# A change to a kernel

A Trainium2 kernel in Tile for eight cores. Each change is traced through the code before it is run; then its result is given, and at the end why.

## The inputs

From the reference program:

~~~python
D_MODEL = 1024
BATCH = 1
SEQ = 256
DEPTH = 2
CHUNK = 64
N_A_LAYERS = DEPTH // 2
N_B_LAYERS = DEPTH - N_A_LAYERS
M_HEADS = 4
M_QK_DIM = D_MODEL // (2 * M_HEADS)
M_V_DIM = D_MODEL // M_HEADS
M_QK_WIDTH = M_HEADS * M_QK_DIM
M_V_WIDTH = M_HEADS * M_V_DIM
M_IN_WIDTH = 2 * M_QK_WIDTH + 2 * M_V_WIDTH + 2 * M_HEADS
GATE_SOFTCAP = 15.0
MH_NORM_EPS = 1e-6
A_HEADS = 16
A_KV_HEADS = 4
A_HEAD_DIM = D_MODEL // A_HEADS
A_GROUP = A_HEADS // A_KV_HEADS
A_KV_WIDTH = A_KV_HEADS * A_HEAD_DIM
WINDOW = 128
WINDOW_CHUNKS = WINDOW // CHUNK
ROPE_THETA = 10000.0
N_EXPERTS = 16
N_GROUPS = 4
EXPERTS_PER_GROUP = N_EXPERTS // N_GROUPS
TOP_K = 2
D_FF_EXPERT = D_MODEL // 2
DN_ALPHA = (2.0 * DEPTH) ** 0.25
DN_BETA = (8.0 * DEPTH) ** -0.25
LN_EPS = 1e-5
kernel_name = 'yoco_mlstm_swa_sink_grouped_moe_deepnorm'
~~~

The reference program's inputs, by name, type and shape, before any split over the cores:

~~~text
x: bfloat16 [1, 256, 1024]
w_in_a: bfloat16 [1, 1024, 3080]
b_gates_a: bfloat16 [1, 8]
mh_norm_a: bfloat16 [1, 1024]
w_out_a: bfloat16 [1, 1024, 1024]
w_kv_shared: bfloat16 [1024, 512]
w_q_b: bfloat16 [1, 1024, 1024]
sinks_b: bfloat16 [1, 16]
w_out_b: bfloat16 [1, 1024, 1024]
w_router: bfloat16 [1024, 16]
b_router: bfloat16 [16]
w_gu: bfloat16 [2, 16, 1024, 1024]
w_down: bfloat16 [2, 16, 512, 1024]
ln_g: bfloat16 [2, 2, 1024]
ln_b: bfloat16 [2, 2, 1024]
~~~

## The kernel

This version passes the check below.

~~~python
import numpy as np
import ml_dtypes
import concourse.bass as bass
import concourse.tile as tile
from concourse import mybir
from contextlib import ExitStack
BF = mybir.dt.bfloat16
F32 = mybir.dt.float32
ALU = mybir.AluOpType
ACT = mybir.ActivationFunctionType
AX = mybir.AxisListType
ENG = mybir.EngineType
GROUPS = [list(range(8))]
C8 = ("core_a", "core_b", "hbm")
ALPHA = float(4.0 ** 0.25)
BIG = 1.0e30
def input_shard_spec():
    return {
        "mh_norm_a": (None, C8),
        "w_gu": (None, C8, None, None),
        "w_down": (None, C8, None, None),
        "w_q_b": (None, None, C8),
    }
def _consts():
    p = np.arange(128)
    blk = ((p[:, None] % 32) == (p[None, :] % 32)).astype(np.float32) / 1024.0
    iota1 = np.broadcast_to(np.arange(1, 65, dtype=np.float32)[None, :], (128, 64))
    pick = np.zeros((128, 2, 32), np.float32)
    for t in range(2):
        pick[p, t, t * 16 + p % 16] = 1.0
    cb = np.concatenate([blk, iota1, pick.reshape(128, 64)], axis=1)
    inv = 10000.0 ** (-np.arange(0, 64, 2, dtype=np.float32) / 64.0)
    ang = np.arange(256, dtype=np.float32)[:, None] * inv[None, :].astype(np.float32)
    c, s = np.cos(ang), np.sin(ang)
    tab = np.concatenate([c, -s, s], axis=1).astype(np.float32).reshape(2, 128, 96).transpose(1, 0, 2)
    return np.ascontiguousarray(cb).astype(ml_dtypes.bfloat16), np.ascontiguousarray(tab)
def bc(ap, axis, n):
    a = ap.unsqueeze(axis)
    shape = list(a.shape)
    shape[axis] = n
    return a.to_broadcast(shape)
def kernel(tc, ins, outs):
    nc = tc.nc
    V, S, G, T, SP = nc.vector, nc.scalar, nc.gpsimd, nc.tensor, nc.sync
    out = outs[0]
    cb_np, tab_np = _consts()
    cb_d = nc.inline_tensor(cb_np, name="cb_d")
    tab_d = nc.inline_tensor(tab_np, name="tab_d")
    pid = nc.partition_id()
    hid = pid // 2
    par = pid % 2
    def after(dma, inst):
        tc.add_manual_dep(dma.ins, inst.ins.name,
                          mybir.DependencyInfo(mybir.DependencyClass.Sync, mybir.DependencyReason.DATA),
                          reason="load pacing")
    with ExitStack() as es:
        es.enter_context(tc.manual_schedule())
        cpool = es.enter_context(tc.sbuf_pool(name="const", bufs=1))
        wpool = es.enter_context(tc.sbuf_pool(name="wts", bufs=1))
        ap_ = es.enter_context(tc.sbuf_pool(name="act", bufs=1))
        mp = es.enter_context(tc.sbuf_pool(name="moe", bufs=1))
        pp = es.enter_context(tc.psum_pool(name="ps", bufs=1))
        yr = ap_.tile([128, 8, 2, 32], BF, name="yr")
        orr = ap_.tile([128, 8, 32], BF, name="orr")
        hr = ap_.tile([128, 8, 256], BF, name="hr")
        ar = ap_.tile([128, 8, 256], BF, name="ar")
        gk_ = [ap_.tile([128, 2, 2], BF, name=f"gk{l}") for l in range(2)]
        mk_ = [ap_.tile([128, 2, 2], BF, name=f"mk{l}") for l in range(2)]
        zr = cpool.tile([128, 256], F32, name="zr")
        V.memset(zr[:], 0.0)
        wz = zr[:].bitcast(BF)
        epsln = cpool.tile([128, 1], F32, name="epsln")
        V.memset(epsln[:], 1e-5)
        onesb = cpool.tile([128, 128], BF, name="onesb")
        V.memset(onesb[:], 1.0)
        tri2 = cpool.tile([128, 2, 128], BF, name="tri2")
        identb, trib = tri2[:, 0, :], tri2[:, 1, :]
        for out_, op_ in ((identb, ALU.is_equal), (trib, ALU.is_ge)):
            G.affine_select(out_, onesb[:], [[1, 128]], op_, 0.0, base=0, channel_multiplier=-1)
        sel4 = cpool.tile([4, 128], BF, name="sel4")
        for base_, mult_, step_ in ((0, -32, 1), (31, 32, -1)):
            G.affine_select(sel4[:], onesb[0:4, :] if step_ > 0 else sel4[:], [[step_, 128]], ALU.is_ge, 0.0, base=base_,
                            channel_multiplier=mult_)
        id512 = cpool.tile([128, 128], BF, name="id512")
        neg512 = cpool.tile([1, 4], BF, name="neg512")
        recv = [yr, hr, orr, ar] + gk_ + mk_
        cc = es.enter_context(tc.collective(replica_groups=GROUPS, shared_outs=[t[:] for t in recv], sems=16))
        free_sems = list(cc.sems)
        def exchange(dst_ap, src_ap, **kw):
            sem = free_sems.pop(0)
            cc.remote_dma_broadcast_einops(dst_ap, src_ap, remote_sem=sem, **kw)
            cc.wait_inc(sem, 16, acquire=[dst_ap])
        def ps(tag, shape, dt=F32):
            return pp.tile(shape, dt, tag=tag, name="ps_" + tag)
        def warm(n, tag, first=None):
            t_ = ps(tag, [128, 512]) if n else None
            if first is not None:
                T.matmul(t_[:, 0:256], wz[:, 0:128], first, start=True, stop=True)
            for _ in range(n):
                T.matmul(t_[:], wz[:, 0:128], wz, start=True, stop=True)
        def act_set(i):
            S.add_instruction(mybir.InstLoadActFuncSet(act_func_set_id=i, name=nc.get_next_instruction_name(),
                                                       engine=ENG.Activation, ins=[], outs=[]))
        sa_cm = tc.sbuf_pool(name="sa", bufs=1)
        sa = sa_cm.__enter__()
        x_d = ins["x"][0]
        xs = sa.tile([128, 2, 1024], BF, name="xs", tag="xs")
        CB = cpool.tile([128, 256], BF, name="CB")
        CF = cpool.tile([128, 640], F32, name="CF")
        win_d = ins["w_in_a"][0].rearrange("(a p) n -> p a n", p=128)
        wq_a = sa.tile([128, 8, 128], BF, name="wq_a")
        wk_a = sa.tile([128, 8, 128], BF, name="wk_a")
        wv_a = sa.tile([128, 8, 256], BF, name="wv_a")
        wo_a = sa.tile([128, 8, 128], BF, name="wo_a")
        wg8 = cpool.tile([128, 8, 8], BF, name="wg8")
        bg8 = cpool.tile([1, 8], BF, name="bg8")
        gnv = cpool.tile([128, 1], BF, name="gnv")
        xo = ap_.tile([128, 256], BF, name="xo")
        brb = cpool.tile([128, 16], BF, name="brb")
        brb2 = cpool.tile([128, 4, 2, 4], BF, name="brb2")
        wrb = cpool.tile([128, 8, 16], BF, name="wrb")
        dum = cpool.tile([1, 1], F32, name="dum")
        lngb = cpool.tile([128, 2, 4, 256], BF, name="lngb")
        lng, lnb = lngb[:, 0], lngb[:, 1]
        lnc = cpool.tile([4, 2, 4, 256], BF, name="lnc")
        lnq = cpool.tile([128, 2, 8], BF, name="lnq")
        bW = cpool.tile([128, 2, 16], F32, name="bW")
        wrf = cpool.tile([128, 8, 16], F32, name="wrf")
        ropet = cpool.tile([128, 2, 96], F32, name="ropet")
        snk16 = cpool.tile([128, 16], BF, name="snk16")
        snk = cpool.tile([1, 2], BF, name="snk")
        id8 = cpool.tile([128, 128], BF, name="id8")
        negrow = cpool.tile([1, 64], BF, name="negrow")
        Vw = ap_.tile([128, 4, 64], BF, name="Vw")
        def preload(f):
            S.activation(dum[:], epsln[0:1, :], f)
        def ln_rows(idx, tag):
            pln = ps(tag, [128, 2, 256])
            T.matmul(pln[:], sel4[:], lnc[:, :, idx, :], start=True, stop=True)
            return lambda: S.copy(lngb[:, :, idx, :], pln[:])
        SP.dma_start(out=xs[:, 0, :], in_=x_d[0:128, :])
        S.dma_start(out=xs[:, 1, :], in_=x_d[128:256, :])
        S.dma_start(out=wg8[:], in_=win_d[:, :, 3072:3080])
        S.dma_start(out=bg8[:], in_=ins["b_gates_a"][0:1, :])
        for i, d_ in enumerate((ins["ln_g"], ins["ln_b"])):
            G.dma_start(out=lnc[:, i], in_=d_[:, :, :].rearrange("l k (g c) -> g (l k) c", g=4))
        G.dma_start(out=lnq[:], in_=ins["ln_b"][:, 0, :].rearrange("l (q j) -> q l j", j=8))
        G.dma_start(out=wrb[:], in_=ins["w_router"][:, :].rearrange("(q j) n -> q j n", j=8))
        G.dma_start(out=brb[:], in_=ins["b_router"][:].unsqueeze(0).to_broadcast([128, 16]))
        act_set(6)
        SP.dma_start(out=wq_a[:], in_=win_d[:, :, bass.ds(hid * 128, 128)])
        SP.dma_start(out=CB[:], in_=cb_d[:, :])
        SP.dma_start(out=wk_a[:], in_=win_d[:, :, bass.ds(hid * 128 + 512, 128)])
        SP.dma_start(out=wv_a[:], in_=win_d[:, :, bass.ds(hid * 256 + 1024, 256)])
        SP.dma_start(out=wo_a[:], in_=win_d[:, :, bass.ds(pid * 128 + 2048, 128)])
        SP.dma_start(out=gnv[:], in_=ins["mh_norm_a"][0, :].unsqueeze(1))
        SP.dma_start(out=xo[:], in_=x_d[bass.ds(pid * 32, 32), :].rearrange("t (g c) -> g t c", g=4))
        woa = wpool.tile([128, 8, 1024], BF, name="woa", tag="wo")
        woa_d = ins["w_out_a"][0].rearrange("(a p) n -> p a n", p=128)
        for i in range(4):
            SP.dma_start(out=woa[:, 2 * i:2 * i + 2, :], in_=woa_d[:, 2 * i:2 * i + 2, :])
        wgu = [wpool.tile([128, 2, 8, 1024], BF, name=f"wgu{l}") for l in range(2)]
        wdn = [wpool.tile([128, 2, 4, 1024], BF, name=f"wdn{l}") for l in range(2)]
        def gu_piece(l, k, n=2):
            e, i = k // 8, k % 8
            src = ins["w_gu"][l, e].rearrange("(a p) n -> p a n", p=128)
            return SP.dma_start(out=wgu[l][:, e, i:i + n, :], in_=src[:, i:i + n, :])
        def dn_piece(l, k, f=slice(0, 4)):
            e, q = k % 2, k // 2
            src = ins["w_down"][l, e].rearrange("(a p) n -> p a n", p=128)
            return SP.dma_start(out=wdn[l][:, e, f, q * 256:q * 256 + 256], in_=src[:, f, q * 256:q * 256 + 256])
        gu_piece(0, 0)
        gu_piece(0, 2, 1)
        blkb, iota1 = CB[:, 0:128], CB[:, 128:192]
        pick = CB[:, 192:256].rearrange("p (t m) -> p t m", t=2)
        identf, trif, blkf, mbig, onesf = (CF[:, i * 128:(i + 1) * 128] for i in range(5))
        ones256 = cpool.tile([128, 1], BF, name="ones256")
        V.memset(ones256[:], 1.0 / 256.0)
        V.memset(onesf, 1.0)
        m15 = cpool.tile([128, 1], F32, name="m15")
        V.memset(m15[:], -15.0)
        leps = cpool.tile([128, 1], F32, name="leps")
        V.memset(leps[:], float(np.log(1e-6)))
        G.tensor_copy(identf, identb)
        G.tensor_copy(trif, trib)
        G.tensor_scalar(mbig, trib, -BIG, BIG, ALU.mult, ALU.add)
        G.tensor_copy(blkf, blkb)
        gnf = cpool.tile([128, 1], F32, name="gnf")
        G.memset(Vw[:, 0, :], 0.0)
        G.memset(negrow[:], -BIG)
        G.memset(neg512[:], -512.0)
        G.tensor_scalar(id512[:], identb, 512.0, None, ALU.mult)
        G.tensor_scalar(id8[:], identb, 0.125, None, ALU.mult)
        G.tensor_copy(gnf[:], gnv[:])
        r2x = ap_.tile([128, 2, 256], BF, name="r2", tag="r2")
        xa = sa.tile([128, 256], F32, name="xa")
        G.tensor_scalar(xa[:], xo[:], ALPHA, None, ALU.mult)
        G.tensor_copy(r2x[:, 0, :], xa[:])
        G.tensor_tensor(r2x[:, 1, :], xa[:], r2x[:, 0, :], ALU.subtract)
        warm(8, "b7")
        xT = sa.tile([128, 8, 256], BF, name="xT")
        for i in range(2):
            pt = [ps(f"b{2 * i + hf}", [128, 4, 128], BF) for hf in range(2)]
            for a in range(8):
                T.transpose(pt[a // 4][:, a % 4, :], xs[:, i, a * 128:(a + 1) * 128], identb)
            V.tensor_copy(xT[:, 0:4, i * 128:(i + 1) * 128], pt[0][:])
            S.copy(xT[:, 4:8, i * 128:(i + 1) * 128], pt[1][:])
        warm(1, "b7")
        pg = ps("b4", [128, 2, 8])
        for i in range(2):
            T.matmul(pg[:, i, :], onesb[0:1, :], bg8[:], start=True, stop=False)
            for a in range(8):
                T.matmul(pg[:, i, :], xT[:, a, i * 128:(i + 1) * 128], wg8[:, a, :], start=False, stop=a == 7)
        r4 = sa.tile([128, 2, 2, 1], F32, name="r4")
        S.activation(r4[:], pg[:].rearrange("p i (f h) -> p i f h", f=2)[:, :, :, bass.ds(hid, 1)], ACT.Exp,
                     scale=2.0 / 15.0)
        V.tensor_scalar(r4[:], r4[:], 1.0, None, ALU.add)
        V.reciprocal(r4[:], r4[:])
        r2g = r4[:].rearrange("p i f h -> p i (f h)")
        lf = sa.tile([128, 2], F32, name="lf")
        S.activation(lf[:], r2g[:, :, 1], ACT.Exp, scale=30.0, bias=m15[:, 0:1])
        S.activation(lf[:], lf[:], ACT.Ln, bias=1.0)
        li = sa.tile([128, 2], F32, name="li")
        V.tensor_scalar(li[:], r2g[:, :, 0], -30.0, 15.0, ALU.mult, ALU.add)
        pq = ps("b5", [128, 256])
        pk = ps("b6", [128, 256])
        for a in range(8):
            T.matmul(pq[:], wq_a[:, a, :], xT[:, a, :], start=a == 0, stop=a == 7)
        pG = ps("b7", [128, 2])
        T.matmul(pG[:], trif, lf[:], start=True, stop=True)
        T.matmul(pG[:, 1:2], onesf, lf[:, 0:1], start=False, stop=True, skip_group_check=True)
        Gc = sa.tile([128, 2], F32, name="Gc")
        ac = sa.tile([128, 2], F32, name="ac")
        V.tensor_tensor(ac[:], pG[:], li[:], ALU.add)
        V.tensor_copy(Gc[:], pG[:])
        pa = ps("b1", [128, 256])
        for a in range(4):
            T.matmul(pk[:], wk_a[:, a, :], xT[:, a, :], start=a == 0, stop=False)
        for i in range(2):
            T.transpose(pa[:, i * 128:(i + 1) * 128], ac[:, i:i + 1].to_broadcast([128, 128]), identf)
        for a in range(4, 8):
            T.matmul(pk[:], wk_a[:, a, :], xT[:, a, :], start=False, stop=a == 7)
        q2 = sa.tile([128, 2, 256], BF, name="q2")
        k2 = sa.tile([128, 2, 256], BF, name="k2")
        v2 = sa.tile([128, 2, 2, 256], BF, name="v2")
        S.copy(q2[:, 0, :], pq[:])
        V.tensor_tensor(q2[:, 1, :], pq[:], q2[:, 0, :], ALU.subtract)
        S.copy(k2[:, 0, :], pk[:])
        Mx = sa.tile([128, 256], F32, name="Mx")
        V.tensor_tensor_scan(Mx[:], pa[:], zr[:], 0.0, ALU.max, ALU.max)
        Em = sa.tile([128, 256], F32, name="Em")
        V.tensor_tensor(Em[:].rearrange("p (a b) -> p a b", a=2), Mx[:].rearrange("p (a b) -> p a b", a=2),
                        bc(mbig, 1, 2), ALU.add)
        V.tensor_tensor(k2[:, 1, :], pk[:], k2[:, 0, :], ALU.subtract)
        pv = [ps("b0", [128, 256]), ps("b3", [128, 256])]
        for a in range(8):
            T.matmul(pv[0][:], xT[:, a, 0:128], wv_a[:, a, :], start=a == 0, stop=a == 7)
        dg = sa.tile([128, 128], F32, name="dg")
        Mc = sa.tile([128, 2], F32, name="Mc")
        for i in range(2):
            V.scalar_tensor_tensor(dg[:], Mx[:, i * 128:(i + 1) * 128], 1.0, identf, ALU.mult, ALU.mult,
                                   accum_out=Mc[:, i:i + 1])
        em = sa.tile([128, 2], F32, name="em")
        V.tensor_tensor(em[:], Gc[:], Mc[:], ALU.subtract)
        D = sa.tile([128, 384], F32, name="D")
        S.activation(D[:, 128:256], Mx[:, 128:256], ACT.Exp, bias=ac[:, 0:1], scale=-1.0)
        S.activation(D[:, 0:128], Em[:, 0:128], ACT.Exp, bias=ac[:, 0:1], scale=-1.0)
        S.activation(D[:, 256:384], Em[:, 128:256], ACT.Exp, bias=ac[:, 1:2], scale=-1.0)
        pS = ps("b2", [128, 384])
        for n, (a, b) in enumerate(((0, 0), (0, 1), (1, 0))):
            T.matmul(pS[:, 0:256], k2[:, a, 0:128], q2[:, b, :], start=n == 0, stop=n == 2)
        for n, (a, b) in enumerate(((0, 0), (0, 1), (1, 0))):
            T.matmul(pS[:, 256:384], k2[:, a, 128:256], q2[:, b, 128:256], start=n == 0, stop=n == 2)
        for a in range(8):
            T.matmul(pv[1][:], xT[:, a, 128:256], wv_a[:, a, :], start=a == 0, stop=a == 7)
        po = ps("b1", [128, 256])
        for a in range(8):
            T.matmul(po[:], wo_a[:, a, :], xT[:, a, :], start=a == 0, stop=a == 7)
        late = sa.tile([128, 1024], F32, name="late", tag="xs")
        P32, y1, y32 = late[:, 0:384], late[:, 384:640], late[:, 640:896]
        P2 = sa.tile([128, 2, 384], BF, name="P2")
        V.scalar_tensor_tensor(P32, pS[:], float(128 ** -0.5), D[:], ALU.mult, ALU.mult)
        S.copy(v2[:, 0, 0, :], pv[0][:])
        S.copy(P2[:, 0, :], P32)
        S.copy(v2[:, 0, 1, :], pv[1][:])
        V.tensor_tensor(v2[:, 1, 0, :], pv[0][:], v2[:, 0, 0, :], ALU.subtract)
        V.tensor_tensor(P2[:, 1, :], P32, P2[:, 0, :], ALU.subtract)
        V.tensor_tensor(v2[:, 1, 1, :], pv[1][:], v2[:, 0, 1, :], ALU.subtract)
        sg_ = sa.tile([128, 256], F32, name="sg_")
        V.tensor_scalar(sg_[:], po[:], -80.0, None, ALU.max)
        S.activation(em[:], em[:], ACT.Exp, scale=2.0, bias=leps[:, 0:1])
        S.activation(sg_[:], sg_[:], ACT.Exp, scale=-1.0)
        S.activation(sg_[:], sg_[:], ACT.Ln, bias=1.0)
        pst_ = ps("b7", [128, 4])
        pnum = ps("b5", [128, 2, 256])
        for n, (a, b) in enumerate(((0, 0), (1, 0), (0, 1))):
            for hv in range(2):
                T.matmul(pnum[:, hv, :], v2[:, a, 0, hv * 128:hv * 128 + 128], P2[:, b, 0:256], start=n == 0 and hv == 0,
                         stop=True, skip_group_check=n + hv > 0)
                T.matmul(pnum[:, hv, 128:256], v2[:, a, 1, hv * 128:hv * 128 + 128], P2[:, b, 256:384], start=False,
                         stop=True, skip_group_check=True)
            if n == 0:
                T.matmul(pst_[:, 0:1], P2[:, 0, 0:128], onesb[:, 0:1], start=True, stop=True)
                T.matmul(pst_[:, 1:2], P2[:, 0, 128:256], onesb[:, 0:1], start=True, stop=False)
                T.matmul(pst_[:, 1:2], P2[:, 0, 256:384], onesb[:, 0:1], start=False, stop=True)
        d2 = sa.tile([128, 2], F32, name="d2")
        S.activation(d2[:], pst_[:, 0:2], ACT.Square, scale=1e-3)
        V.tensor_tensor(d2[:], d2[:], em[:], ALU.max)
        n2 = sa.tile([128, 2, 256], BF, name="n2")
        S.activation(n2[:], pnum[:], ACT.Square)
        S.activation(sg_[:], sg_[:], ACT.Exp, scale=-1.0)
        pms = ps("b4", [128, 2])
        for i in range(2):
            for hv in range(2):
                T.matmul(pms[:, i:i + 1], n2[:, hv, i * 128:(i + 1) * 128], ones256[:], start=hv == 0, stop=hv == 1)
        rows0 = ln_rows(0, "b6")
        warm(2, "b7")
        rs = sa.tile([128, 2], F32, name="rs")
        for i in range(2):
            S.activation(rs[:, i:i + 1], pms[:, i:i + 1], ACT.Ln, bias=d2[:, i:i + 1])
        S.activation(rs[:], rs[:], ACT.Exp, scale=-0.5)
        V.tensor_tensor(y1.unsqueeze(1), sg_[:].unsqueeze(1), pnum[:, bass.ds(par, 1), :], ALU.mult)
        prs = ps("b1", [128, 256])
        for i in range(2):
            T.transpose(prs[:, i * 128:(i + 1) * 128], rs[:, i:i + 1].to_broadcast([128, 128]), identf)
        yb = sa.tile([128, 8, 2, 32], BF, name="yb")
        y32v = y32.rearrange("p (a b) -> p a b", a=8)
        for i in range(2):
            c = slice(i * 128, i * 128 + 128)
            V.scalar_tensor_tensor(y32[:, c], y1[:, c], gnf[:, 0:1], prs[:, c], ALU.mult, ALU.mult)
            S.copy(yb[:, 4 * i:4 * i + 4, 0, :], y32v[:, 4 * i:4 * i + 4])
        i_y = []
        for i in range(2):
            i_y.append(V.tensor_tensor(yb[:, 4 * i:4 * i + 4, 1, :], y32v[:, 4 * i:4 * i + 4], yb[:, 4 * i:4 * i + 4, 0, :],
                                      ALU.subtract))
        rows0()
        warm(8, "b7")
        exchange(yr[:].rearrange("p a b c -> p a (b c)"), yb[:].rearrange("p a b c -> p (a b c)"),
                 rearrange="R p (S c) -> S p R c")
        after(gu_piece(0, 3, 1), i_y[0])
        for k in range(4, 12, 2):
            after(gu_piece(0, k), i_y[1])
        sa_cm.__exit__(None, None, None)
        G.tensor_copy(wrf[:], wrb[:])
        G.tensor_scalar(brb2[:], bc(brb[:].rearrange("p (a b) -> p a b", a=4), 2, 2), 0.5, None, ALU.mult)
        def late_loads():
            yield SP.dma_start(out=ropet[:], in_=tab_d[:, :, :])
            yield SP.dma_start(out=snk16[:], in_=ins["sinks_b"][0:1, :].to_broadcast([128, 16]))
        def sink_terms():
            G.tensor_copy(snk[:], snk16[0:1, bass.ds(pid * 2, 2)])
        def parts2(h):
            r2 = ap_.tile([128, 2, 256], BF, name="r2", tag="r2")
            S.mul(r2[:, 0, :], h, ALPHA)
            V.scalar_tensor_tensor(r2[:, 1, :], h, ALPHA, r2[:, 0, :], ALU.mult, ALU.subtract)
            return r2
        def residual(r2):
            pz = [ps(t, [128, 128]) for t in ("b0", "b3")]
            for hf in range(2):
                for i in range(2):
                    T.matmul(pz[hf][:], identb, r2[:, i, hf * 128:hf * 128 + 128], start=i == 0, stop=True,
                             skip_group_check=i > 0)
            return pz
        h2T_done = []
        def layer_norm(idx, pz, last=False, hb=None, fill=0):
            st = ap_.tile([128, 4], F32, name="st", tag="st")
            sq = ap_.tile([128, 256], F32, name="sq", tag="sq")
            for hf in range(2):
                S.activation(sq[:, hf * 128:hf * 128 + 128], pz[hf][:], ACT.Square, accum_out=st[:, 2 + hf:3 + hf])
                V.tensor_reduce(st[:, 1 - hf:2 - hf], pz[1 - hf][:], AX.X, ALU.add)
            pst = ps("b7", [128, 4])
            T.matmul(pst[:], blkf, st[:], start=True, stop=True)
            if idx == 0:
                pb = ps("b5", [128, 2, 16])
                for l in range(2):
                    for j in range(8):
                        T.matmul(pb[:, l, :], lnq[:, l, j:j + 1].to_broadcast([128, 128]), wrb[:, j, :], start=j == 0,
                                 stop=j == 7)
            warm(fill, "b4")
            mv = ap_.tile([128, 2], F32, name="mv", tag="mv")
            V.tensor_reduce(mv[:], pst[:].rearrange("p (a b) -> p a b", b=2), AX.X, ALU.add)
            nv = ap_.tile([128, 1], F32, name="nv", tag="nv")
            V.scalar_tensor_tensor(nv[:], mv[:, 0:1], mv[:, 0:1], mv[:, 1:2], ALU.mult, ALU.subtract)
            rstd = ap_.tile([128, 1], F32, name="rstd", tag="rstd")
            S.activation(rstd[:], nv[:], ACT.Ln, bias=epsln[:, 0:1], scale=-1.0)
            S.activation(rstd[:], rstd[:], ACT.Exp, scale=-0.5)
            z = ap_.tile([128, 256], F32, name="z", tag="z")
            if idx % 2 == 0:
                cj = lambda t_: t_.rearrange("p (c j) -> p c j", j=8)
                zp = z[:].rearrange("p (j c) -> p c j", j=8)
                for hf in range(2):
                    V.scalar_tensor_tensor(zp[:, 16 * hf:16 * hf + 16, :], cj(pz[hf][:]), mv[:, 0:1],
                                           cj(lng[:, idx, hf * 128:hf * 128 + 128]), ALU.subtract, ALU.mult)
                zT = ap_.tile([128, 8, 32], F32, name="zT", tag="zT")
                V.transpose(zT[:].rearrange("p a b -> p (a b)"), z[:])
                if idx == 0:
                    S.copy(bW[:], pb[:])
                h = ap_.tile([128, 256], F32, name="h", tag=f"h{idx}")
                V.scalar_tensor_tensor(cj(h[:]), zp, rstd[:, 0:1], cj(lnb[:, idx, :]), ALU.mult, ALU.add)
                return h, zT, rstd
            for hf in range(2):
                c = slice(hf * 128, hf * 128 + 128)
                V.scalar_tensor_tensor(z[:, c], pz[hf][:], mv[:, 0:1], lng[:, idx, c], ALU.subtract, ALU.mult)
            if hb is not None:
                V.scalar_tensor_tensor(hb[:].rearrange("p (j c) -> p c j", j=8), z[:].rearrange("p (c j) -> p c j", j=8),
                                       rstd[:, 0:1], lnb[:, idx, :].rearrange("p (c j) -> p c j", j=8), ALU.mult, ALU.add)
                hb_t = ap_.tile([128, 8, 32], BF, name="hb_t")
                h2T_done.append(V.transpose(hb_t[:].rearrange("p a b -> p (a b)"), hb[:]))
            h = ap_.tile([128, 256], BF if last else F32, name="h", tag=f"h{idx}")
            V.scalar_tensor_tensor(h[:], z[:], rstd[:, 0:1], lnb[:, idx, :], ALU.mult, ALU.add)
            return h if hb is None else (h, hb_t)
        def proj32(pz, parts, w):
            for hf in range(2):
                for part in parts:
                    for j in range(8):
                        for g in range(4):
                            c = 256 * g + 128 * hf
                            T.matmul(pz[hf][32 * g:32 * g + 32, :], part(j), w[:, j, c:c + 128],
                                     start=False, stop=True, skip_group_check=True)
        sm = lambda n, w: mp.tile([128, w], F32, name=n, tag=n)
        def moe(l, hzr, loads, last=False, hb2=None):
            idx = 2 * l + 1
            h, zT, rstd = hzr
            hb = mp.tile([128, 256], BF, name="hb", tag="hb")
            i_hb = S.copy(hb[:], h[:])
            gk = gk_[l]
            exchange(hr[:], hb[:], repeat="R (q p) c -> S (R p) q c", sizes=dict(p=16, q=8))
            for f in loads[0]:
                after(f(), i_hb)
            pl = ps("b1", [128, 16])
            for j in range(8):
                for g in range(4):
                    T.matmul(pl[32 * g:32 * g + 32, :], zT[:, j, :], wrf[:, j, :], start=j == 0, stop=j == 7)
            warm(11 if l else 8, "b7")
            nmx, se = sm("nmx", 1), sm("se", 1)
            lg = sm("lg", 16)
            V.scalar_tensor_tensor(lg[:], pl[:], rstd[:, 0:1], bW[:, l, :], ALU.mult, ALU.add)
            V.tensor_reduce(nmx[:], lg[:], AX.X, ALU.max, negate=True)
            ex = mp.tile([128, 4, 2, 4], F32, name="ex", tag="ex")
            S.activation(ex[:], bc(lg[:].rearrange("p (a b) -> p a b", a=4), 2, 2), ACT.Exp, bias=nmx[:, 0:1],
                         accum_out=se[:])
            preload(ACT.Tanh)
            sel = mp.tile([128, 4, 8], F32, name="sel", tag="sel")
            V.scalar_tensor_tensor(sel[:].rearrange("p a b -> p (a b)"), brb2[:].rearrange("p a b c -> p (a b c)"),
                                   se[:, 0:1], ex[:].rearrange("p a b c -> p (a b c)"), ALU.mult, ALU.add)
            pr = mp.tile([128, 4, 4, 3], F32, name="pr", tag="pr")
            nxt = sel[:, :, 1:5]
            nxt = type(nxt)(nxt.tensor, nxt.offset, list(nxt.ap) + [(1, 3)])
            V.tensor_tensor(pr[:], bc(sel[:, :, 0:4], 3, 3), nxt, ALU.add)
            be, gm = sm("be", 16), sm("gm", 1)
            V.tensor_reduce(gm[:], pr[:].rearrange("p a b c -> p (a b c)"), AX.X, ALU.max)
            V.tensor_reduce(be[:], pr[:].rearrange("p a b c -> p (a b) c"), AX.X, ALU.max)
            mt = mp.tile([128, 16], BF, name="mt", tag="mt")
            mk = mk_[l]
            a2a = dict(rearrange="R (t p) (S f) -> S (R p) t f", sizes=dict(p=16, t=2, f=2))
            i_m = V.tensor_scalar(mt[:], be[:], gm[:, 0:1], None, ALU.is_ge)
            exchange(mk[:], mt[0:32, :], **a2a)
            wv, ws, rw = sm("wv", 16), sm("ws", 1), sm("rw", 1)
            V.scalar_tensor_tensor(wv[:].rearrange("p (a b) -> p a b", a=4), be[:].rearrange("p (a b) -> p a b", a=4),
                                   gm[:, 0:1], ex[:, :, 0, :], ALU.is_ge, ALU.mult, accum_out=ws[:])
            V.reciprocal(rw[:], ws[:])
            gt = mp.tile([128, 16], BF, name="gt", tag="gt")
            V.tensor_scalar(gt[:], wv[:], rw[:, 0:1], None, ALU.mult)
            exchange(gk[:], gt[0:32, :], **a2a)
            for f in loads[1]:
                after(f(), i_m)
            r2 = parts2(h[:])
            if l == 0:
                for i in range(1, 4):
                    ln_rows(i, f"b{i + 1}")()
            mk4 = mk[:].rearrange("p t e -> p (t e)")
            ppos = ps("b1", [128, 4])
            T.matmul(ppos[:], onesb[0:1, :], neg512[:], start=True, stop=True)
            for lhs_ in (id512[:], trib):
                T.matmul(ppos[:], lhs_, mk4, start=False, stop=True, skip_group_check=True)
            T.matmul(ppos[:, 2:4], onesb[:], mk[:, 0, :], start=False, stop=True, skip_group_check=True)
            pcnt = ps("b6", [128, 2])
            for t in range(2):
                T.matmul(pcnt[:], onesb[:], mk[:, t, :], start=t == 0, stop=t == 1)
            key = mp.tile([128, 4], F32, name="key", tag="key")
            cnt = mp.tile([1, 1], mybir.dt.int32, name="cnt", tag="cnt")
            count = [lambda: V.tensor_reduce(cnt[:], pcnt[0:1, :], AX.X, ALU.max), lambda: V.tensor_copy(key[:], ppos[:])]
            asrc = mp.tile([128, 4, 2, 256], BF, name="asrc", tag="asrc")
            hr4 = hr[:].rearrange("p (g t) c -> p g t c", t=2)
            def slot_rows(pos):
                SL = mp.tile([128, 2, 128], BF, name="SL", tag="SL")
                hs = mp.tile([128, 8, 128], BF, name="hs", tag="hs")
                pos2 = pos[:].rearrange("p (t e) -> p t e", t=2)
                for e in range(2):
                    V.tensor_tensor(SL[:, :, 64 * e:64 * e + 64], bc(iota1, 1, 2), bc(pos2[:, :, e], 2, 64), ALU.is_equal)
                while count:
                    count.pop()()
                for e in range(2):
                    c = slice(64 * e, 64 * e + 64)
                    for q in range(2):
                        ph = ps((("b2", "b3"), ("b4", "b0"))[e][q], [128, 4, 64])
                        for k in range(4):
                            kt = 4 * q + k
                            for t in range(2):
                                T.matmul(ph[:, k, :], hr4[:, kt // 2, t, (kt % 2) * 128:(kt % 2) * 128 + 128],
                                         SL[:, t, c], start=t == 0, stop=t == 1)
                        (V.tensor_copy if q == 0 else S.copy)(hs[:, 4 * q:4 * q + 4, c], ph[:])
                pst = ps("b5", [128, 2, 128])
                pgs = ps("b7", [128, 2])
                for t in range(2):
                    T.matmul(pst[:, t, :], SL[:, t, :], identb, start=True, stop=True)
                    T.matmul(pgs[:], SL[:, t, :], gk[:, t, :], start=t == 0, stop=t == 1)
                gs = sm("gs", 1)
                for e in range(2):
                    V.tensor_scalar(gs[64 * e:64 * e + 64, :], pgs[64 * e:64 * e + 64, e:e + 1], 0.5, None, ALU.mult)
                SLT = mp.tile([128, 2, 128], BF, name="SLT", tag="SLT")
                S.copy(SLT[:], pst[:])
                return hs, gs, SLT
            av = mp.tile([128, 4, 128], BF, name="av", tag="av")
            sg = mp.tile([128, 8, 64], F32, name="sg", tag="sg")
            yv = mp.tile([128, 2, 512], BF, name="yv", tag="yv")
            def glu(pgu, sgs, dst):
                S.activation(sgs, pgu[:, 0, :], ACT.Tanh, scale=0.5)
                V.scalar_tensor_tensor(sgs, sgs, 1.0, pgu[:, 0, :], ALU.add, ALU.mult)
                V.tensor_tensor(dst, sgs, pgu[:, 1, :], ALU.mult)
            def overflow_pass():
                V.tensor_scalar(key[:], key[:], -64.0, None, ALU.add)
                hs, gs, SLT = slot_rows(key)
                with tc.For_i(0, 2, 1) as e_:
                    with tc.For_i(0, 4, 1) as f_:
                        pgu = ps("b6", [128, 2, 64])
                        for gu in range(2):
                            for kt in range(8):
                                T.matmul(pgu[:, gu, :], wgu[l][:, bass.ds(e_, 1), kt, bass.ds(f_ * 128 + gu * 512, 128)],
                                         hs[:, kt, bass.ds(e_ * 64, 64)], start=kt == 0, stop=kt == 7)
                        glu(pgu, sg[:, 0, :], av[:, bass.ds(f_, 1), bass.ds(e_ * 64, 64)])
                for dh in range(2):
                    py = ps(f"b{2 + dh}", [128, 512])
                    for f in range(4):
                        for e in range(2):
                            T.matmul(py[64 * e:64 * e + 64, :], av[:, f, 64 * e:64 * e + 64],
                                     wdn[l][:, e, f, dh * 512:(dh + 1) * 512], start=f == 0, stop=f == 3)
                    V.tensor_scalar(yv[:, dh, :], py[:], gs[:, 0:1], None, ALU.mult)
                    for t in range(2):
                        po_ = ps(f"b{4 + t}", [128, 512])
                        T.matmul(po_[:], SLT[:, t, :], yv[:, dh, :], start=True, stop=True)
                        dst = asrc[:, 2 * dh:2 * dh + 2, t, :]
                        V.tensor_tensor(dst, po_[:].rearrange("p (a b) -> p a b", a=2), dst, ALU.add)
            hs, gs, SLT = slot_rows(ppos)
            n_tok = nc.values_load(cnt[:], min_val=0, max_val=256)
            for e in range(2):
                for f in range(4):
                    pgu = ps(("b6", "b7", "b1", "b5")[f], [128, 2, 64])
                    for gu in range(2):
                        for kt in range(8):
                            T.matmul(pgu[:, gu, :], wgu[l][:, e, kt, gu * 512 + f * 128:gu * 512 + (f + 1) * 128],
                                     hs[:, kt, 64 * e:64 * e + 64], start=kt == 0, stop=kt == 7)
                    glu(pgu, sg[:, 4 * e + f, :], av[:, f, 64 * e:64 * e + 64])
            py = [ps(t, [128, 256]) for t in ("b2", "b3", "b4", "b0")]
            def down(q, fs=range(4)):
                fe = [(f, e) for f in fs for e in range(2)]
                if l == 0 and q == 3:
                    fe.sort(key=lambda i: i[1])
                for f, e in fe:
                    T.matmul(py[q][64 * e:64 * e + 64, :], av[:, f, 64 * e:64 * e + 64],
                             wdn[l][:, e, f, q * 256:q * 256 + 256], start=f == 0, stop=f == 3)
            def scale(q):
                dst = yv[:, q // 2, q % 2 * 256:q % 2 * 256 + 256]
                if q % 2 == 0:
                    V.tensor_scalar(dst, py[q][:], gs[:, 0:1], None, ALU.mult)
                else:
                    S.mul(dst, py[q][:], gs[:, 0:1])
            def scatter(q):
                i_ = None
                for t in range(2):
                    po_ = ps(f"b{((6, 7), (1, 5), (2, 3), (4, 0) if l else (6, 7))[q][t]}", [128, 256])
                    T.matmul(po_[:], SLT[:, t, :], yv[:, q // 2, q % 2 * 256:q % 2 * 256 + 256], start=True, stop=True)
                    if t == 0:
                        i_ = V.tensor_copy(asrc[:, q, t, :], po_[:])
                    else:
                        S.copy(asrc[:, q, t, :], po_[:])
                return i_
            down(0, range(3))
            down(1, range(3))
            down(0, range(3, 4))
            scale(0)
            down(1, range(3, 4))
            scale(1)
            down(2)
            if l == 0:
                scatter(0)
                scale(2)
                scatter(1)
                down(3)
                scale(3)
            else:
                scale(2)
                down(3)
                scale(3)
                scatter(0)
                scatter(1)
            scatter(2)
            i_a = scatter(3)
            with tc.If(n_tok > 64):
                with tc.For_i(0, 3, 1):
                    overflow_pass()
            exchange(ar[:].rearrange("p a c -> p (a c)"), asrc[:].rearrange("p a b c -> p (a b c)"),
                     rearrange="R (S p) f -> S (R p) f", sizes=dict(p=16))
            act_set(6)
            for f in loads[2]:
                after(f(), i_a)
            pz = residual(r2)
            warm(6, "b4")
            for hf in range(2):
                for t in range(2):
                    for g in range(4):
                        T.matmul(pz[hf][32 * g:32 * g + 32, :], pick[:, t, :],
                                 ar[:, 2 * g + t, hf * 128:hf * 128 + 128], start=False, stop=True,
                                 skip_group_check=True)
            return layer_norm(idx, pz, last, hb2)
        pz = residual(r2x)
        proj32(pz, [lambda j: yr[:, j, 0, :], lambda j: yr[:, j, 1, :]], woa)
        h1 = layer_norm(0, pz, fill=4)
        sc = es.enter_context(tc.sbuf_pool(name="sc", bufs=1, reuse_waits="tile"))
        wq = sc.tile([128, 8, 128], BF, name="wq")
        wkv = sc.tile([128, 8, 128], BF, name="wkv")
        wob = wpool.tile([128, 8, 1024], BF, name="wob", tag="wo")
        wkv_d = ins["w_kv_shared"][:, :].rearrange("(p j) n -> p j n", j=8)
        wob_d = ins["w_out_b"][0].rearrange("(a p) n -> p a n", p=128)
        qkv_l = [lambda: SP.dma_start(out=wq[:], in_=ins["w_q_b"][0].rearrange("(p j) n -> p j n", j=8)),
                 lambda: SP.dma_start(out=wkv[:, :, 0:64], in_=wkv_d[:, :, bass.ds(hid * 64, 64)]),
                 lambda: SP.dma_start(out=wkv[:, :, 64:128], in_=wkv_d[:, :, bass.ds(hid * 64 + 256, 64)])]
        o_l = [lambda i=i: SP.dma_start(out=wob[:, 2 * i:2 * i + 2, :], in_=wob_d[:, 2 * i:2 * i + 2, :])
               for i in range(4)]
        gu_parts = [[(12, 1), (13, 1), (14, 2)], [(0, 1), (1, 1), (2, 2), (4, 2), (6, 2), (8, 1), (9, 1), (10, 2), (12, 2), (14, 2)]]
        gu_l = [[lambda l=l, k=k, n=n: gu_piece(l, k, n) for k, n in p] for l, p in enumerate(gu_parts)]
        dn_l = [[lambda l=l, k=k: dn_piece(l, k) for k in range(8)] for l in range(2)]
        dn_end = [lambda f=f: dn_piece(0, 7, f) for f in (slice(0, 2), slice(2, 4))]
        late_it = late_loads()
        small = [lambda: next(late_it)] * 2
        h2b = sc.tile([128, 256], BF, name="h2b")
        h2, h2T = moe(0, h1, [gu_l[0][0:1], gu_l[0][1:3] + dn_l[0][0:7] + dn_end + qkv_l + small,
                             o_l[0:2] + gu_l[1][0:1]], hb2=h2b)
        exchange(hr[:], h2T[:].rearrange("p a b -> p (a b)"), repeat="R p f -> S p R f")
        sink_terms()
        for f in o_l[2:4] + gu_l[1][1:6]:
            after(f(), h2T_done[0])
        r22 = parts2(h2[:])
        pS2 = [ps(f"b{6 + u}", [128, 129]) for u in range(2)]
        def sink_col(u):
            T.matmul(pS2[u][:, 128:129], onesb[0:1, :], snk[:, u % 2:u % 2 + 1], start=True, stop=True)
        warm(6, "b5", h2b[:])
        sink_col(0)
        sink_col(1)
        hT_ = sc.tile([128, 8, 256], BF, name="hT_")
        for i in range(2):
            V.tensor_copy(hT_[:, :, i * 128:(i + 1) * 128].rearrange("p j (r t) -> p r j t", r=4),
                          hr[:, 4 * i:4 * i + 4, :].rearrange("p r (j t) -> p r j t", j=8))
        qk = [sc.tile([128, 192], BF, name=f"qk{i}") for i in range(2)]
        ru = sc.tile([128, 6, 32], F32, name="ru")
        rw_ = [sc.tile([128, 3, 2, 32], F32, name=f"rw_{i}") for i in range(2)]
        qkT = sc.tile([128, 2, 256], BF, name="qkT")
        pqkv = [ps(f"b{1 + i}", [128, 256]) for i in range(2)]
        for i in range(2):
            for c, w_ in ((slice(0, 128), wq), (slice(128, 256), wkv)):
                for j in range(8):
                    T.matmul(pqkv[i][:, c], hT_[:, j, i * 128:(i + 1) * 128], w_[:, j, :], start=j == 0, stop=j == 7)
        pvs = ps("b3", [128, 2, 64])
        for j in range(8):
            T.matmul(pvs[:, 0, :], hT_[:, j, 64:192], wkv[:, j, 64:128], start=j == 0, stop=j == 7)
        for j in range(8):
            T.matmul(pvs[64:128, 1, :], hT_[:, j, 0:64], wkv[:, j, 64:128], start=j == 0, stop=j == 7)
        S.copy(Vw[:, 1, :], pqkv[0][:, 192:256])
        qk1 = sc.tile([128, 192], F32, name="qk1")
        S.copy(qk1[:], pqkv[1][:, 0:192])
        S.copy(Vw[:, 3, :], pqkv[1][:, 192:256])
        S.copy(Vw[:, 2, :], pvs[:, 0, :])
        S.copy(Vw[64:128, 0, :], pvs[64:128, 1, :])
        for i in range(2):
            x_ = (pqkv[0][:, 0:192], qk1[:])[i]
            x6 = x_.rearrange("p (a c) -> p a c", c=32)
            x3 = x_.rearrange("p (a b c) -> p a b c", a=3, b=2)
            for b in range(2):
                (G if i == 1 and b == 0 else V).tensor_tensor(rw_[i][:, :, b, :], x3[:, :, 1 - b, :],
                                        bc(ropet[:, i, 32 + 32 * b:64 + 32 * b], 1, 3), ALU.mult)
            V.tensor_tensor(ru[:], x6, bc(ropet[:, i, 0:32], 1, 6), ALU.mult)
            V.tensor_tensor(qk[i][:].rearrange("p (a c) -> p a c", c=32), ru[:],
                            rw_[i][:].rearrange("p a b c -> p (a b) c"), ALU.add)
        for u in (2, 3):
            pS2.append(ps(f"b{u - 1}", [128, 129]))
        for i in range(2):
            pT = ps(f"b{4 + i}", [128, 2, 128])
            T.matmul(pT[:, 0, :], qk[i][:, 0:128], id8[:], start=True, stop=True)
            for hh in range(2):
                T.matmul(pT[64 * hh:64 * hh + 64, 1, :], qk[i][:, 128:192], identb, start=True, stop=True)
            S.copy(qkT[:, :, i * 128:(i + 1) * 128], pT[:])
        sink_col(2)
        sink_col(3)
        for i in range(2):
            for hh in range(2):
                pS_ = pS2[2 * i + hh]
                hs_ = slice(64 * hh, 64 * hh + 64)
                for b in range(2):
                    c = 2 * i + b
                    rows = slice(64 * b, 64 * b + 64)
                    qT_ = qkT[hs_, 0, 64 * c:64 * c + 64]
                    if c == 0:
                        T.matmul(pS_[rows, 0:64], onesb[0:1, 0:64], negrow[:], start=True, stop=True)
                        T.matmul(pS_[rows, 64:128], qT_, qkT[hs_, 1, 0:64], start=True, stop=True)
                    else:
                        T.matmul(pS_[rows, 0:128], qT_, qkT[hs_, 1, 64 * c - 64:64 * c + 64], start=True, stop=True)
        warm(5, "b0")
        nb, den, rd = (sc.tile([128, 4], F32, name=n) for n in ("nb", "den", "rd"))
        Pa = sc.tile([128, 4, 129], BF, name="Pa")
        Pn = sc.tile([128, 4, 128], BF, name="Pn")
        PT = sc.tile([128, 4, 128], BF, name="PT")
        for u in range(4):
            V.tensor_reduce(nb[:, u:u + 1], pS2[u][:], AX.X, ALU.max, negate=True)
            S.activation(Pa[:, u, :], pS2[u][:], ACT.Exp, bias=nb[:, u:u + 1], accum_out=den[:, u:u + 1])
        for i in range(2):
            V.reciprocal(rd[:, 2 * i:2 * i + 2], den[:, 2 * i:2 * i + 2])
            for u in (2 * i, 2 * i + 1):
                V.tensor_scalar(Pn[:, u, :], Pa[:, u, 0:128], rd[:, u:u + 1], None, ALU.mult)
        pov = ps("b5", [128, 256])
        oT = sc.tile([128, 256], BF, name="oT")
        def pv_mm(u):
            i, hh = u // 2, u % 2
            for b in range(2):
                c = 2 * i + b
                T.matmul(pov[64 * hh:64 * hh + 64, 64 * c:64 * c + 64], Vw[:, c, :], PT[:, u, 64 * b:64 * b + 64],
                         start=True, stop=True)
        def turn(u):
            pPT = ps(f"b{(4, 6, 7, 1)[u]}", [128, 128], BF)
            T.transpose(pPT[:], Pn[:, u, :], identb)
            (V.tensor_copy if u == 3 else S.copy)(PT[:, u, :], pPT[:])
        for u in range(3):
            turn(u)
        pv_mm(0)
        turn(3)
        pv_mm(1)
        S.copy(oT[:, 0:128], pov[:, 0:128])
        pv_mm(2)
        pv_mm(3)
        i_o = V.tensor_copy(oT[:, 128:256], pov[:, 128:256])
        exchange(orr[:], oT[:], rearrange="R p (S c) -> S p R c")
        for f in gu_l[1][6:10]:
            after(f(), i_o)
        pz2 = residual(r22)
        warm(4, "b7")
        proj32(pz2, [lambda j: orr[:, j, :]], wob)
        h3 = layer_norm(2, pz2, fill=6)
        h4 = moe(1, h3, [[], dn_l[1], []], last=True)
        parts = [(0, 0, 16), (0, 16, 32), (1, 0, 32), (2, 0, 32), (3, 0, 32)]
        for g, a, b in parts:
            p = slice(32 * g + a, 32 * g + b)
            exchange(hr[p], h4[p, :], repeat="R p f -> S p R f")
        for n, (g, a, b) in enumerate(parts):
            (S if n % 2 == 0 else SP).dma_start(
                out=out[0, :, g * 256:(g + 1) * 256].rearrange("(r t) c -> t r c", t=32)[a:b],
                in_=hr[32 * g + a:32 * g + b, :, :])
~~~

## The check

Each version is built for the chip and then run in the instruction-level simulator with its race detector on. The run must end, and the outputs must be finite and agree with the reference within bounds. A version can fail by a data race, a semaphore race, a deadlock, NaN or inf, wrong values, a read of memory that it has not written, or a refusal by the build. The simulator fills memory that was never written with NaN and refuses most reads of bytes that still belong to an earlier tile. Tile gives a tile its slot at its first write; tiles of one tag take their slots in the order in which the code first writes them, while other ready work may be reordered; a deadlock over slots is found when the kernel is built.

## Change 1, to the kernel above

~~~diff
--- before.py
+++ after.py
@@ -646,10 +646,7 @@
         warm(6, "b5", h2b[:])
         sink_col(0)
         sink_col(1)
-        hT_ = sc.tile([128, 8, 256], BF, name="hT_")
-        for i in range(2):
-            V.tensor_copy(hT_[:, :, i * 128:(i + 1) * 128].rearrange("p j (r t) -> p r j t", r=4),
-                          hr[:, 4 * i:4 * i + 4, :].rearrange("p r (j t) -> p r j t", j=8))
+        hT_ = lambda j, a, b: hr[:, a // 32:b // 32, 32 * j:32 * j + 32]
         qk = [sc.tile([128, 192], BF, name=f"qk{i}") for i in range(2)]
         ru = sc.tile([128, 6, 32], F32, name="ru")
         rw_ = [sc.tile([128, 3, 2, 32], F32, name=f"rw_{i}") for i in range(2)]
@@ -658,12 +655,12 @@
         for i in range(2):
             for c, w_ in ((slice(0, 128), wq), (slice(128, 256), wkv)):
                 for j in range(8):
-                    T.matmul(pqkv[i][:, c], hT_[:, j, i * 128:(i + 1) * 128], w_[:, j, :], start=j == 0, stop=j == 7)
+                    T.matmul(pqkv[i][:, c], hT_(j, i * 128, i * 128 + 128), w_[:, j, :], start=j == 0, stop=j == 7)
         pvs = ps("b3", [128, 2, 64])
         for j in range(8):
-            T.matmul(pvs[:, 0, :], hT_[:, j, 64:192], wkv[:, j, 64:128], start=j == 0, stop=j == 7)
+            T.matmul(pvs[:, 0, :], hT_(j, 64, 192), wkv[:, j, 64:128], start=j == 0, stop=j == 7)
         for j in range(8):
-            T.matmul(pvs[64:128, 1, :], hT_[:, j, 0:64], wkv[:, j, 64:128], start=j == 0, stop=j == 7)
+            T.matmul(pvs[64:128, 1, :], hT_(j, 0, 64), wkv[:, j, 64:128], start=j == 0, stop=j == 7)
         S.copy(Vw[:, 1, :], pqkv[0][:, 192:256])
         qk1 = sc.tile([128, 192], F32, name="qk1")
         S.copy(qk1[:], pqkv[1][:, 0:192])
~~~

### Trace

1. The hunks, in order.
 - Hunk 1 removes tile `hT_` ([128, 8, 256] BF, 4096 B per partition, pool `sc`) and its two `V.tensor_copy` from `hr`. It makes `hT_` a lambda that gives `hr[:, a // 32:b // 32, 32 * j:32 * j + 32]`.
 - Hunk 2, first part: the `pqkv[i]` matmuls (banks b1, b2) take `hT_(j, i*128, i*128+128)` as stationary operand.
 - Hunk 2, second part: the `pvs` matmuls (b3) take `hT_(j, 64, 192)` and `hT_(j, 0, 64)`.

2. Does the lambda name the same elements? The old copy put `hr[p, 4i+r, 32j+t]` at `hT_[p, j, 128i+32r+t]`.
 - First trip, i=0, j=0: `hr[:, 0:4, 0:32]`, column 32r+t; this equals old columns 0..127.
 - Middle trip, i=1, j=3: a=128, b=256 gives `hr[:, 4:8, 96:128]`; equal to old columns 128..255 of j=3.
 - Last trip, j=7: `hr[:, 4:8, 224:256]`, ending exactly at the 256-wide row.
 - `hT_(j, 64, 192)` is slots 2:6, columns 64..191. `hT_(j, 0, 64)` is slots 0:2, columns 0..63.
 All the bounds are multiples of 32, so the floor division loses nothing.

3. Is the operand legal for TensorE? Dim 0 is 128 partitions with a one-row step. The later dims are [256, 4] and [1, 32], or [256, 2] and [1, 32]. The Trainium skill's SBUF page says an operand is a start address with step/num pairs in a 4-D layout, the later dims stepping along the partition. Step 256 fits 16 bits, and the largest offset is 7·256+255 = 2047, inside the 2048-element row. The column count is 4·32 = 128 for M, matching `pqkv[i][:, c]` and `pvs[:, 0, :]`; 2·32 = 64 matches `pvs[64:128, 1, :]`. The dtype stays bf16 on both sides. What remains is whether the builder compares a 3-D stationary shape with the output's 128 partitions by product of free dims; the printed code has no other stationary operand with two unmerged free dims. Its moving operand `lnc[:, :, idx, :]` is multi-dim. No printed line shows a refusal, so this stays a residue.

4. Who writes `hr` before the first PE read? `exchange(hr[:], h2T[:]..., repeat="R p f -> S p R f")` with `cc.wait_inc(sem, 16, acquire=[dst_ap])`. The acquire covers the whole of `hr`, and readers take their dependency from it. The removed VectorE copies carried that wait; now the first `pqkv` matmul carries it on TensorE. `slot_rows` already has TensorE read `hr4` as a stationary operand after an exchange made through the same helper. The write reaches the reader.

5. Could a peer overwrite `hr` while these matmuls still read? The next writer is `exchange(hr[:], hb[:], ...)` in `moe(1)`. A peer sends that after its `h3`, which needs `orr` from every core. This core's `orr` send reads `oT`. Which matmuls does `oT` cover?
 - `pqkv[0]` and `pqkv[1]`: columns 0:192 go through `qk`, `qkT`, `pS2`, `Pa`, `PT` to `pov`; columns 192:256 go into `Vw[:, 1, :]` and `Vw[:, 3, :]`.
 - `pvs[:, 0, :]` goes into `Vw[:, 2, :]`, read at c=2.
 - `pvs[64:128, 1, :]` goes into `Vw[64:128, 0, :]`, read at c=0 by `pv_mm(0)` and `pv_mm(1)`.
 Every matmul's completion therefore precedes the `oT` copies and so the send; the peers' writes follow the receipt. The chain that once ended at the two copies now ends at the matmuls, and it still precedes the send.

6. Space and slots: `sc` shrinks by 4096 B. `wq`, `wkv` and `h2b` are allocated earlier and stay put; `qk` and later tiles may move down over old `sa` bytes, which `reuse_waits="tile"` covers for each tile. No later line names `hT_` as a tile, so nothing reads an unwritten one.

7. PSUM: the `pqkv` matmuls can start earlier. Banks b1, b2 and b3 were last used by `scatter(1)` and `scatter(2)`, whose reading copies end before the `ar` send. Tags and start flags are unaltered: each column range in a bank finishes its eight-matmul group before the next `start=True`. Neighbours on TensorE, `sink_col(0)` and `sink_col(1)`, write b6 and b7. No bank gains a second engine.

8. Weighing: values, ordering and space all close. The riskiest new access is TensorE's direct read of the receive buffer `hr` against the `moe(1)` exchange; `exchange(orr[:], oT[:], ...)` closes it. The small remaining risk is a build refusal of the two-free-dim stationary operand. The forecast is a pass.

Verdict before the run: it passes the check (chance of passing: 85 in 100).

### Result

The version was refused by the build.

~~~text
AssertionError: matmul: the stationary operand (lhsT) lowers to [[2048, 128], [256, 4], [1, 32]], which must be a [K, M] pattern with exactly one free dimension (got 3 dims including the partition dim); slice or rearrange lhsT so its free dims merge (the compiler back end: "RHS AP can only have one free dimension")
~~~

## Trying a fix

The message says that a stationary operand must have one free dimension and that this one lowers to [[2048, 128], [256, 4], [1, 32]]. That is `hr[:, 0:4, 0:32]`, the first `hT_(j, i * 128, i * 128 + 128)`: four slots 256 elements apart, 32 columns in each, which cannot merge. Steps 3 and 8 left this open as a residue. The new lambda set it off, since the removed copy had made the 128 columns contiguous. Both `pvs` calls carry the same slip, with [256, 4] and [256, 2]. A repair has to present each slot alone, [[2048, 128], [1, 32]], and put its 32 rows in the matching output partitions, as `moe` does for `pl`. Re-laying the receive buffer would need an untried exchange pattern, and restoring the copy would undo the change.

~~~diff
--- before.py
+++ after.py
@@ -647,5 +647,5 @@
         sink_col(0)
         sink_col(1)
-        hT_ = lambda j, a, b: hr[:, a // 32:b // 32, 32 * j:32 * j + 32]
+        hT_ = lambda j, r: hr[:, r, 32 * j:32 * j + 32]
         qk = [sc.tile([128, 192], BF, name=f"qk{i}") for i in range(2)]
         ru = sc.tile([128, 6, 32], F32, name="ru")
@@ -656,10 +656,13 @@
             for c, w_ in ((slice(0, 128), wq), (slice(128, 256), wkv)):
                 for j in range(8):
-                    T.matmul(pqkv[i][:, c], hT_(j, i * 128, i * 128 + 128), w_[:, j, :], start=j == 0, stop=j == 7)
+                    for r in range(4):
+                        T.matmul(pqkv[i][32 * r:32 * r + 32, c], hT_(j, 4 * i + r), w_[:, j, :], start=j == 0, stop=j == 7)
         pvs = ps("b3", [128, 2, 64])
         for j in range(8):
-            T.matmul(pvs[:, 0, :], hT_(j, 64, 192), wkv[:, j, 64:128], start=j == 0, stop=j == 7)
+            for r in range(4):
+                T.matmul(pvs[32 * r:32 * r + 32, 0, :], hT_(j, 2 + r), wkv[:, j, 64:128], start=j == 0, stop=j == 7)
         for j in range(8):
-            T.matmul(pvs[64:128, 1, :], hT_(j, 0, 64), wkv[:, j, 64:128], start=j == 0, stop=j == 7)
+            for r in range(2):
+                T.matmul(pvs[64 + 32 * r:96 + 32 * r, 1, :], hT_(j, r), wkv[:, j, 64:128], start=j == 0, stop=j == 7)
         S.copy(Vw[:, 1, :], pqkv[0][:, 192:256])
         qk1 = sc.tile([128, 192], F32, name="qk1")
~~~

Each stationary operand is now 32 contiguous columns, and its output is one 32-partition quadrant, so every quadrant has its own eight-matmul group, as for `pl`. Slots 4i+r, 2+r and r keep the token rows. The matmul count rises from 48 to 176 with no new tile. The remaining risk is the direct reads of `hr`, which the build refusal had hidden from the race detector; the `orr` send follows all of them, so a pass is likely. Chance of passing: 91 in 100.

The patched version passed the check.

The run confirms that 32-wide single-slot operands build, and that direct reads of `hr` give right values without a reported race; the patched version was not run on a chip. The patch cures the fault and keeps the copy out. It gives up the wide stationary operands, with 176 matmuls in place of 48. The `pqkv` and `pvs` hunks were not run separately. The printed code shows no further place to mend.

## Why change 1 failed

The build's rule decides the case: a stationary operand must lower to a [K, M] pattern, so its free dimensions have to merge into one. Two dimensions of more than one element each merge only where the outer step equals the inner count times the inner step, and the slots of `hr` do not meet that. Before the change, the removed tile protected these matmuls: `hT_[:, j, i * 128:(i + 1) * 128]` is one contiguous run.

On a chip. The build refuses this version, so no program exists and nothing reaches a chip.

The trace in hindsight. Step 3 went wrong. It derived the right pattern and cleared it by the general 4-D layout on the Trainium skill's SBUF page. That layout bounds operands in general; the stationary one has a tighter rule here. The step then named the open question itself and closed it as "a residue" because "No printed line shows a refusal".

The evidence it cited, the moving operand `lnc[:, :, idx, :]`, says nothing of `lhsT`. The printed code advised caution: stationary operands such as `xT[:, a, 0:128]`, `SL[:, t, :]` and `hr4[:, kt // 2, t, (kt % 2) * 128:(kt % 2) * 128 + 128]` each have one free dimension, and the removed copies gathered four 32-wide pieces into one run.

Step 4's comparison with `slot_rows` holds for the wait only, since `hr4` there is sliced to one run. Step 7 misnamed the last users of two banks, with no part in the refusal: after `scatter(2)`, `overflow_pass` also uses b2 and b3, and `residual(r2)` puts `pz[1]` in b3, which `layer_norm` reads after the `ar` exchange, not before the send. Step 8 ranked the receive buffer as the riskiest access; the operand's shape was, and the patched version passed with direct reads of that buffer. Step 5, which put those reads before the `orr` send, holds.

To carry over. When a change gives a matmul's stationary operand a new access pattern, as by dropping the copy that made it contiguous, write out its [step, count] pairs and check that the free dimensions merge into one; a legal general access pattern or a multi-dimensional moving operand does not show that.
